# A change to a kernel

A Trainium2 kernel in Tile. Each change is traced through the code before it is run; then its result is given, and at the end why.

## The inputs

From the reference program:

~~~python
D_MODEL = 1024
BATCH = 1
SEQ = 2048
DEPTH = 1
D_PLE = 256
GRID_W = 64
D_NA = D_MODEL // 2
NA_HEADS = 8
NA_HEAD_DIM = D_NA // NA_HEADS
NA_WIN_H = 8
NA_WIN_W = 16
NA_QBLOCK_W = 16
NA_KBLOCK_W = 32
NA_BIAS_H = 2 * NA_WIN_H - 1
NA_BIAS_W = 2 * NA_WIN_W - 1
D_ML = D_MODEL - D_NA
ML_HEADS = 4
ML_HEAD_DIM = D_ML // ML_HEADS
ML_CONV = 5
ML_CHUNK = 128
N_GATES = 4 * ML_HEADS
D_IN = 3 * D_NA + 4 * D_ML + N_GATES
D_MIX = D_NA + D_ML
N_GROUPS = 4
EXPERTS_PER_GROUP = 8
N_EXPERTS = N_GROUPS * EXPERTS_PER_GROUP
TOP_K = 2
D_EXPERT = 512
MOE_BLOCK = 128
EPS = 1e-6
NEG_INF = -1e30
kernel_name = 'hybrid_na2d_mlstm_hmoe_encoder'
_drawn_inputs = setup_inputs
def setup_inputs(seed: int = 0) -> dict:
    key = jax.random.key(seed)
    ks = jax.random.split(key, 26)
    f32 = jnp.float32
    def nrm(k, shape, scale):
        return jax.random.normal(k, shape, f32) * scale
    def gain(k, shape):
        return 1.0 + nrm(k, shape, 0.02)
    f_bias = jnp.linspace(3.0, 6.0, ML_HEADS, dtype=f32)
    b_gate = jnp.concatenate([
        nrm(ks[2], (DEPTH, ML_HEADS), 0.1),
        f_bias + nrm(ks[3], (DEPTH, ML_HEADS), 0.1),
        nrm(ks[4], (DEPTH, ML_HEADS), 0.1),
        f_bias + nrm(ks[5], (DEPTH, ML_HEADS), 0.1)], axis=-1)
    return {
        'x': nrm(ks[0], (BATCH, SEQ, D_MODEL), 1.0),
        'p': nrm(ks[1], (DEPTH, BATCH, SEQ, D_PLE), 1.0),
        'w_in': nrm(ks[6], (DEPTH, D_MODEL, D_IN), D_MODEL ** -0.5),
        'b_gate': b_gate,
        'conv_w': nrm(ks[7], (DEPTH, ML_CONV, 2 * D_ML), ML_CONV ** -0.5),
        'conv_b': nrm(ks[8], (DEPTH, 2 * D_ML), 0.02),
        'rpb': nrm(ks[9], (DEPTH, NA_HEADS, NA_BIAS_H, NA_BIAS_W), 0.1),
        'g_na': gain(ks[10], (DEPTH, D_NA)),
        'g_ml': gain(ks[11], (DEPTH, D_ML)),
        'w_out': nrm(ks[12], (DEPTH, D_MIX, D_MODEL), D_MIX ** -0.5),
        'g_mix': gain(ks[13], (DEPTH, D_MODEL)),
        'g_moe': gain(ks[14], (DEPTH, D_MODEL)),
        'w_route_group': nrm(ks[15], (DEPTH, D_MODEL, N_GROUPS), D_MODEL ** -0.5),
        'b_route_group': nrm(ks[16], (DEPTH, N_GROUPS), 0.01),
        'w_route_expert': nrm(ks[17], (DEPTH, D_MODEL, N_EXPERTS), D_MODEL ** -0.5),
        'b_route_expert': nrm(ks[18], (DEPTH, N_EXPERTS), 0.01),
        'w_exp_gate': nrm(ks[19], (DEPTH, N_EXPERTS, D_MODEL, D_EXPERT), D_MODEL ** -0.5),
        'w_exp_up': nrm(ks[20], (DEPTH, N_EXPERTS, D_MODEL, D_EXPERT), D_MODEL ** -0.5),
        'w_exp_down': nrm(ks[21], (DEPTH, N_EXPERTS, D_EXPERT, D_MODEL), D_EXPERT ** -0.5),
        'g_ple': gain(ks[22], (DEPTH, D_MODEL)),
        'w_ple': nrm(ks[23], (DEPTH, D_PLE, D_MODEL), D_PLE ** -0.5),
        'w_ple_gate': nrm(ks[24], (DEPTH, D_MODEL, D_MODEL), D_MODEL ** -0.5),
        'g_final': gain(ks[25], (D_MODEL,)),
    }
def setup_inputs(seed=0):
    import zlib
    import numpy as np
    out = dict(_drawn_inputs(seed))
    spreads = {}
    factors = {'conv_b': 5.146,
     'g_na': 8.677,
     'g_ml': 16.028,
     'b_route_group': 29.642,
     'b_route_expert': 15.853,
     'g_ple': 64.0,
     'g_final': 7.855,
     'g_moe': 4.965}
    for name, (base, spread) in spreads.items():
        noise = np.random.default_rng([zlib.crc32(name.encode()), seed]).standard_normal(out[name].shape)
        drawn = base * np.exp(spread * noise) if base else spread * noise
        out[name] = jnp.asarray(drawn.astype(out[name].dtype))
    for name, factor in factors.items():
        out[name] = (out[name] * factor).astype(out[name].dtype)
    return out
~~~

## The kernel

This version passes the check below. Parts that the changes do not touch are left out, as marked.

~~~python
import math
from contextlib import ExitStack
import concourse.bass as bass
import concourse.tile as tile
from concourse import mybir
from concourse._compat import with_exitstack
F32 = mybir.dt.float32
R32 = mybir.dt.float32r
BF16 = mybir.dt.bfloat16
I32 = mybir.dt.int32
AF = mybir.ActivationFunctionType
OP = mybir.AluOpType
AX = mybir.AxisListType
PSUM = bass.MemoryType.PSUM
DRAM = bass.MemoryType.DRAM
S = 2048
D = 1024
EPS = 1e-6
NEG = -1e30
CONV = 5
def bcast_rows(ap, n, parts=128, off=0):
    return bass.AP(tensor=ap.tensor, offset=ap.offset + off, ap=[[0, parts], [1, n]])
# ... lines 23 to 29 left out
):
# ... lines 31 to 34 left out
    dpool = ctx.enter_context(tc.tile_pool(name="scratch", bufs=1, space=DRAM))
    cpool = ctx.enter_context(tc.tile_pool(name="consts", bufs=1))
    q_s = dpool.tile([8, 128, S], F32, name="q_s")
    kh_s = dpool.tile([8, 64, S], F32, name="kh_s")
    kl_s = dpool.tile([8, 64, S], F32, name="kl_s")
    v_s = dpool.tile([S, 512], F32, name="v_s")
    qk_s = dpool.tile([1024, S], F32, name="qk_s")
    vm_s = dpool.tile([S, 512], F32, name="vm_s")
    so_s = dpool.tile([S, 512], F32, name="so_s")
    N2, N3 = 10, 3
    NB = 32 + N2 + N3
    NOV = 26
    NT = NB + NOV
    y_s = dpool.tile([2 * S + NT * 128, D], F32, name="y_s")
    ji = cpool.tile([128, 128], I32, name="ji")
    nc.gpsimd.iota(ji, pattern=[[1, 128]], base=0, channel_multiplier=-1)
    ident = cpool.tile([128, 128], F32, name="ident")
    nc.vector.tensor_scalar(ident, ji, 0.0, None, op0=OP.is_equal)
    bg = cpool.tile([128, 16], F32, name="bg")
    nc.sync.dma_start(bg, bcast_rows(b_gate, 16))
    g_i = cpool.tile([128, 2, 4, 16], F32, name="g_i")
    g_f = cpool.tile([128, 2, 4, 16], F32, name="g_f")
    def tok(c):
        return slice(c * 128, c * 128 + 128)
    def rsqrt(pool, ss, n, w):
        v = pool.tile([128, w], F32, name="rs_v")
        nc.vector.tensor_scalar(v, ss, -0.5 / n, -0.5 * EPS, op0=OP.mult, op1=OP.add)
        ri = pool.tile([128, w], I32, name="rs_i")
        nc.vector.tensor_scalar(ri, v.bitcast(I32), 0x7fffffff, 1, op0=OP.bitwise_and, op1=OP.logical_shift_right)
        nc.vector.tensor_scalar(ri, ri, -1, 0x5f3759df - (1 << 22), op0=OP.mult, op1=OP.add)
        r = pool.tile([128, w], F32, name="rs_r")
        t = pool.tile([128, w], F32, name="rs_t")
# ... lines 67 to 76 left out
    def rms_scale(pool, src, n, sq):
        ss = pool.tile([128, 1], F32, name="ss")
        nc.scalar.activation(sq, src, AF.Square, accum_out=ss)
        return rsqrt(pool, ss, n, 1)
    def split(hi, lo, src, sc=1.0):
        nc.scalar.activation(hi, src, AF.Copy, scale=sc)
        if isinstance(sc, float) and sc == 1.0:
            nc.vector.tensor_tensor(lo, src, hi.bitcast(F32), op=OP.subtract)
        else:
            nc.vector.scalar_tensor_tensor(lo, src, sc, hi.bitcast(F32), op0=OP.mult, op1=OP.subtract)
    def sb(stack, name, bufs, side=None):
        return stack.enter_context(tc.tile_pool(name=name, bufs=bufs, side=side, reuse_waits="tile"))
    def psb(stack, name, bufs, side=None):
        return stack.enter_context(tc.tile_pool(name=name, bufs=bufs, space=PSUM, side=side, reuse_waits="tile"))
    RW = 1088
    rp_s = dpool.tile([8, 128, RW], F32, name="rp_s")
    yn_s = dpool.tile([S, 512], F32, name="yn_s")
    nm_s = dpool.tile([128, 128], F32, name="nm_s")
    wi_s = dpool.tile([128, 128], F32, name="wi_s")
    kn_s = dpool.tile([S, 512], F32, name="kn_s")
    cb_s = dpool.tile([16, 128, 516], F32, name="cb_s")
    h_s = dpool.tile([S, D], F32, name="h_s")
    t_s = dpool.tile([S, D], F32, name="t_s")
    ple_s = dpool.tile([S, D], F32, name="ple_s")
    KC0 = (0, 8, 24, 32)
    CT = (0, 1, 1, 2)
    RB = ((0, 0, 12, 0), (8, 4, 16, -4), (16, 12, 16, -4), (24, 20, 12, -4))
    u_c = cpool.tile([128, 8, 16], F32, name="u_c")
    ws_c = cpool.tile([128, 8, 16], F32, name="ws_c")
    gd_c = cpool.tile([128, 8, 16], F32, name="gd_c")
    dcb = cpool.tile([128, 8, 16], F32, name="dcb")
    logit = cpool.tile([128, 16, 36], F32, name="logit")
    rev = cpool.tile([128, 128], F32, name="rev")
    ones = cpool.tile([128, 128], F32, name="ones")
    def gate_prep(gp, gps):
        j2 = gp.tile([128, 128], I32, name="j2", tag="g_b")
# ... lines 113 to 115 left out
        def T(nm, tag=None):
            return gp.tile([128, 128], F32, name=nm, tag=tag or nm)
        def P(shape):
            return gps.tile(shape, F32, name="gps", tag="mm")
        def local(src, nm):
            ps = P([128, 128])
            v = src.rearrange("p d h c -> p (d h c)")
            nc.tensor.matmul(ps[0:64], v[:, 0:64], ident, start=True, stop=True)
            nc.tensor.matmul(ps[64:128], v[:, 64:128], rev, start=True, stop=True)
            t = T(nm)
            nc.vector.tensor_copy(t, ps)
            return t
# ... lines 128 to 150 left out
        cm = gp.tile([128, 1], F32, name="g_cm")
# ... lines 152 to 158 left out
        row = gp.tile([1, 2, 8, 16], F32, name="g_row")
        nc.vector.tensor_copy(row.rearrange("p a b c -> p a (b c)"), pr)
        mrow = gp.tile([1, 8, 17], F32, name="g_mr")
# ... lines 162 to 164 left out
        mp_ = gp.tile([1, 8, 16], F32, name="g_mp")
# ... lines 166 to 170 left out
        mc = gp.tile([128, 1], F32, name="g_mc")
        nc.vector.tensor_copy(mc, pc)
        M = T("g_M", "g_e")
# ... lines 174 to 190 left out
        def turned(src):
            ps = P([128, 128])
            nc.tensor.transpose(ps, src, ident)
            t = gp.tile([128, 128], F32, name="g_t", bufs=2)
            nc.vector.tensor_copy(t, ps)
            return t
# ... lines 197 to 211 left out
    def na_phase(wk, psc):
        v_r = v_s.rearrange("(r c) d -> r c d", c=64)
        qhs, kls = [], []
        for i in range(2):
            qhs.append(wk.tile([128, 512], R32, name=f"qh{i}", bufs=1))
            kls.append(wk.tile([128, 1280], R32, name=f"kl{i}", bufs=1))
            nc.gpsimd.dma_start(qhs[i][64:128, :], na_hot[i])
        gna = wk.tile([128, 512], F32, name="gna", bufs=1)
# ... lines 220 to 223 left out
        def prep(u):
# ... lines 225 to 229 left out
            if h % 4 == 0 and j == 0:
                vL = []
                for rg in range(5):
                    r_ = K0 + 4 * rg
                    vL.append([])
                    for cb in range(4):
                        t = wk.tile([128, 256], F32, name="vL", tag="vL", bufs=22)
# ... lines 237 to 240 left out
            if h % 4 == 0:
                cur["o"] = dict(cur["o"])
                cur["o"][j] = wk.tile([128, 4, 256], F32, name="o_all", bufs=3)
            if j == 0:
                kd = wk.tile([128, 1280], R32, name="kd")
# ... lines 246 to 251 left out
                bt = wk.tile([128, 528], F32, name="bt")
# ... lines 253 to 256 left out
            qt = wk.tile([128, 512], R32, name="qt")
# ... lines 258 to 260 left out
            mn = wk.tile([128, 4], F32, name="mn", bufs=3)
            sm = wk.tile([128, 4], F32, name="sm", bufs=3)
            return cur["k"] + (cur["v"], cur["o"][j], qt, qh, mn, sm)
        def score(u, cb, t):
# ... lines 265 to 271 left out
            sc = psc.tile([128, 512], F32, name="sc")
# ... lines 273 to 276 left out
            pt = wk.tile([128, 512], F32, name="pt", tag="pt", bufs=3)
# ... lines 278 to 283 left out
        def turn_p(u, cb, pt):
            pr, hg, h, j = units[u]
            nch = RB[pr * 2 + j][2] // 4
            tp = psc.tile([128, 4, 128], F32, name="tp")
            for c in range(nch):
                nc.tensor.transpose(tp[:, c, :], pt[:, c * 128:(c + 1) * 128], ident)
            pT = wk.tile([128, 4, 128], F32, name="pT")
            if cb % 2:
                nc.vector.tensor_copy(pT[:, :nch, :], tp[:, :nch, :])
            else:
                nc.scalar.activation(pT[:, :nch, :], tp[:, :nch, :], AF.Copy)
            return pT
        def weigh_v(u, cb, pT, t, po):
# ... lines 297 to 305 left out
            if cb == 3:
                rs = wk.tile([128, 4, 1], F32, name="rs")
# ... lines 308 to 311 left out
        def steps():
            T = {0: prep(0)}
            P, Q, O = {}, {}, {}
            n = len(units) * 4
            for i in range(n + 2):
# ... lines 317 to 325 left out
                if 2 <= i:
                    u, cb = divmod(i - 2, 4)
                    if cb == 0:
                        O[u] = psc.tile([128, 4, 64], F32, name="po", bufs=1)
# ... lines 330 to 332 left out
        def finish(o_all, r0, hg):
            ss = wk.tile([128, 4, 4], F32, name="ss_o")
            for cp in range(2):
                sq = wk.tile([128, 8, 64], F32, name="sq_o", tag="pt", bufs=3)
# ... lines 337 to 346 left out
            for cb in range(4):
                nc.gpsimd.dma_start(yv[r0:r0 + 8, cb * 16:cb * 16 + 16, hg * 256:hg * 256 + 256], o_all[:, cb, :])
        yv = yn_s.rearrange("(r c) d -> r c d", c=64)
        return steps()
    FILL = 8 * 512
    def drain(g):
        for _ in g:
            pass
    def pull(g, n=1):
        for _ in range(n):
            if next(g, self_) is self_:
                return False
        return True
# ... lines 360 to 362 left out
    with ExitStack() as ph:
        apool = sb(ph, "a_act", 2)
        epool = sb(ph, "a_ev", 2)
        pmm = psb(ph, "a_mm", 3)
        gml = epool.tile([128, 512], F32, name="gml", bufs=1)
        cw = epool.tile([128, CONV, 8], F32, name="cw", bufs=1)
        cb_ = epool.tile([128, 8], F32, name="cb_", bufs=1)
        tail = epool.tile([128, 8, 4], F32, name="tail", bufs=1)
        wpools = []
        def load_w(c0, w, sc=1.0):
            wpool = wpools[-1]
            pieces = []
            for k0 in range(0, 8, 2):
                raw = wpool.tile([128, 2, w], F32, name="w_raw", tag="w_raw", bufs=3)
                nc.sync.dma_start(raw, w_in[k0 * 128:(k0 + 2) * 128, c0:c0 + w].rearrange("(k p) c -> p k c", p=128))
                hi = wpool.tile([128, 2, w], R32, name="w_hi", tag="w_hi")
                lo = wpool.tile([128, 2, w], R32, name="w_lo", tag="w_lo")
                split(hi, lo, raw, sc)
                pieces.append((hi, lo))
            return pieces
        aT = {}
        def norm_block(xpool, ptp, b):
            hi = apool.tile([128, 8, 512], R32, name="a_hi", tag="a_hi")
            lo = apool.tile([128, 8, 512], R32, name="a_lo", tag="a_lo")
            aT[b] = (hi, lo)
            for t in range(4):
                r0 = b * 512 + t * 128
                xt = xpool.tile([128, D], F32, name="xt")
                nc.sync.dma_start(xt, x[r0:r0 + 128, :])
                xn = xpool.tile([128, D], F32, name="xn")
                r = rms_scale(xpool, xt, D, xn)
                nc.vector.scalar_tensor_tensor(xn, xt, r, gm, op0=OP.mult, op1=OP.mult)
                for k0 in (0, 4):
                    tp = ptp.tile([128, 4, 128], F32, name="tp")
                    for k in range(4):
                        nc.tensor.transpose(tp[:, k, :], xn[:, (k0 + k) * 128:(k0 + k + 1) * 128], ident)
                    split(hi[:, k0:k0 + 4, t * 128:(t + 1) * 128], lo[:, k0:k0 + 4, t * 128:(t + 1) * 128], tp)
        def group(ps, pairs):
            n = len(pairs)
            cols, c = 0, ps.shape[1]
            for i, (l_, r_) in enumerate(pairs):
                nc.tensor.matmul(ps, l_, r_, start=(i == 0), stop=(i == n - 1))
                cols += c
                if cols >= FILL and i < n - 1:
                    cols = 0
                    yield
        def col_group(W, ct, b):
            hi, lo = aT[b]
            ps = pmm.tile([128, 512], F32, name="mm")
            sl = slice(ct * 128, ct * 128 + 128)
            pairs = []
            for k in range(8):
                wh, wl = (w_[:, k % 2, sl] for w_ in W[k // 2])
                pairs += [(wh, hi[:, k, :]), (wh, lo[:, k, :]), (wl, hi[:, k, :])]
            yield from group(ps, pairs)
            return ps
        def row_group(W, w, b, t):
            hi, lo = aT[b]
            ps = pmm.tile([128, 512], F32, name="mm")
            sl = slice(t * 128, t * 128 + 128)
            pairs = []
            for k in range(8):
                wh, wl = (w_[:, k % 2, :w] for w_ in W[k // 2])
                pairs += [(hi[:, k, sl], wh), (hi[:, k, sl], wl), (lo[:, k, sl], wh)]
            yield from group(ps[:, :w], pairs)
            return ps
        def do_qk(W, u, b, pool, is_k):
            for ct in range(2):
                h0 = u * 4 + ct * 2
                ps = yield from col_group(W, ct, b)
                eh = pool.tile([128, 512], R32, name="eh")
                el = pool.tile([128, 512], R32, name="el")
                if is_k:
                    split(eh, el, ps)
                else:
                    perm = "p (c i j) -> p i c j"
                    split(eh.rearrange(perm, c=4, i=8), el.rearrange(perm, c=4, i=8),
                          ps.rearrange("p (i c j) -> p i c j", c=4, i=8))
                tk = slice(b * 512, b * 512 + 512)
                for j in range(2):
                    pr = slice(j * 64, j * 64 + 64)
                    dh, dl = (kh_s[h0 + j], kl_s[h0 + j]) if is_k else (q_s[h0 + j, 0:64], q_s[h0 + j, 64:128])
                    nc.scalar.dma_start(dh[:, tk], eh.bitcast(F32)[pr])
                    nc.gpsimd.dma_start(dl[:, tk], el.bitcast(F32)[pr])
                yield
        def do_v(W, u, b):
            for t in range(4):
                ps = yield from row_group(W, 256, b, t)
                ev = epool.tile([128, 512], F32, name="ev")
                nc.scalar.activation(ev[:, :256], ps[:, :256], AF.Copy)
                r0 = b * 512 + t * 128
                nc.scalar.dma_start(v_s[r0:r0 + 128, u * 256:u * 256 + 256], ev[:, :256])
                yield
        def do_vog(W, u, b):
            c0 = u * 260
            for t in range(4):
                ps = yield from row_group(W, 260, b, t)
                ev = epool.tile([128, 512], F32, name="ev")
# ... lines 461 to 479 left out
        held = []
        def natural_k(left=0):
            while len(held) > left:
                h, t0, n, acc = held.pop(0)
                for j0 in (0, 512):
                    m = min(n - j0, 512)
                    if m <= 0:
                        continue
                    full, rest = divmod(m, 128)
                    tp = pmm.tile([128, 4, 128], F32, name="mm")
                    kt = epool.tile([128, 4, 128], F32, name="ev")
                    for j in range(0, m, 128):
                        w = min(128, m - j)
                        nc.tensor.transpose(tp[0:w, j // 128, :], acc[:, j0 + j:j0 + j + w], ident)
                    hs = slice(h * 128, h * 128 + 128)
                    r0 = t0 + j0
                    if full:
                        nc.scalar.activation(kt[:, :full, :], tp[:, :full, :], AF.Copy)
                        nc.scalar.dma_start(kn_s[r0:r0 + full * 128, hs].rearrange("(j p) e -> p j e", p=128),
                                            kt[:, :full, :])
                    if rest:
                        nc.scalar.activation(kt[0:rest, full, :], tp[0:rest, full, :], AF.Copy)
                        nc.scalar.dma_start(kn_s[r0 + full * 128:r0 + m, hs], kt[0:rest, full, :])
        def do_mqk(W, u, b):
            for ct in range(2):
                c = u * 2 + ct
                z = epool.tile([128, 520], F32, name="z")
# ... lines 507 to 520 left out
                acc = epool.tile([128, 520], F32, name="acc")
# ... lines 522 to 532 left out
                if c >= 4:
                    held.append((c - 4, t0, n, acc))
                yield
        with ExitStack() as p0:
            wpools.append(sb(p0, "a_w0", 8))
            xpool = sb(p0, "a_x", 2)
            ptp = psb(p0, "a_tp", 2)
            gm = xpool.tile([128, D], F32, name="gm", bufs=1)
            nc.sync.dma_start(gm, bcast_rows(g_mix, D))
            def unit(kind, u):
                if kind == "q":
                    return load_w(u * 256, 256, 0.125), lambda W, b: do_qk(W, u, b, xpool, False)
                if kind == "k":
                    return load_w(512 + u * 256, 256), lambda W, b: do_qk(W, u, b, xpool, True)
                if kind == "v":
                    return load_w(1024 + u * 256, 256), lambda W, b: do_v(W, u, b)
                if kind == "g":
                    return load_w(2560 + u * 260, 260), lambda W, b: do_vog(W, u, b)
                return load_w(1536 + u * 256, 256), lambda W, b: do_mqk(W, u, b)
            def run(units, blocks):
                us = [unit(*u) for u in units]
                for b in blocks:
                    for W, f in us:
                        drain(f(W, b))
            def late(units, blocks):
                us = [unit(*units[0])]
                for i in range(len(units)):
                    if i + 1 < len(units):
                        us.append(unit(*units[i + 1]))
                    W, f = us[i]
                    for b in blocks:
                        yield from f(W, b)
            norm_block(xpool, ptp, 0)
            Wq = unit("q", 0)
            norm_block(xpool, ptp, 1)
            nc.sync.dma_start(gml, bcast_rows(g_ml, 512))
            for j in range(CONV):
# ... lines 570 to 573 left out
            rt = xpool.tile([8, 26, 32], F32, name="xt")
            nc.vector.memset(rt, 0.0)
            nc.sync.dma_start(rt[:, 5:20, 0:31], rpb[0])
            for i in range(8):
                nc.sync.dma_start(bass.AP(tensor=rp_s.tensor, offset=rp_s.offset + i * (16 * RW + 32),
                                          ap=[[128 * RW, 8], [RW + 1, 16], [1, 832]]),
                                  rt.rearrange("h (o a) b -> h o (a b)", o=1).to_broadcast([8, 16, 832]))
            for b in (0, 1):
                drain(Wq[1](Wq[0], b))
            for u in (("q", 1), ("k", 0), ("k", 1), ("v", 0), ("v", 1), ("g", 0), ("g", 1), ("g", 2), ("g", 3),
                      ("m", 0), ("m", 1)):
                run([u], (0, 1))
            run([("m", 2), ("m", 3)], (0, 1))
            natural_k()
            norm_block(xpool, ptp, 2)
            norm_block(xpool, ptp, 3)
            run([("q", 0), ("q", 1)], (2, 3))
            for u in (("k", 0), ("k", 1), ("v", 0), ("v", 1)):
                run([u], (2, 3))
        gw = sb(ph, "g_w", 1)
        wpools.append(sb(ph, "a_w1", 6))
        nas = na_phase(sb(na, "n_w", 2, "right"), psb(na, "n_sc", 2, "right"))
        with tc.manual_schedule(engines={mybir.EngineType.PE}):
            fill = late([("g", 3), ("g", 0), ("g", 1), ("g", 2)] + [("m", u) for u in (2, 3, 0, 1)], (2, 3))
            gate = gate_prep(gw, pmm)
            n = 0
            while pull(fill):
# ... lines 601 to 603 left out
                n += 1
            drain(gate)
            natural_k()
    if stop <= 2:
        return
    w1 = cpool.tile([128, 16], F32, name="w1")
    w2 = cpool.tile([128, 16], F32, name="w2")
    lcs = ExitStack()
    lc = sb(lcs, "l_c", 1)
    with ExitStack() as ph:
        lw = sb(ph, "l_w", 2)
        pqk = psb(ph, "l_qk", 1)
        pst = psb(ph, "l_st", 2)
        io = lc.tile([128, 128], F32, name="io")
        nc.gpsimd.iota(io, pattern=[[1, 128]], base=0, channel_multiplier=0, allow_small_or_imprecise_dtypes=True)
        oh1 = lc.tile([128, 16, 32], F32, name="oh1")
        oh2 = lc.tile([128, 16, 32], F32, name="oh2")
        mk = []
        for d, op in ((0, OP.is_lt), (1, OP.is_gt)):
            m = lc.tile([128, 1, 128], F32, name=f"mk{d}")
            nc.vector.tensor_scalar(m[:, 0, :], ji, 0.0, NEG, op0=op, op1=OP.mult)
            mk.append(m.to_broadcast([128, 4, 128]))
        gmo = lc.tile([128, D], F32, name="gmo")
        nc.sync.dma_start(gmo, bcast_rows(g_moe, D))
        wr = lc.tile([128, 8, 36], F32, name="wr")
        nc.sync.dma_start(wr[:, :, 0:4], w_route_group[0].rearrange("(k p) g -> p k g", p=128))
        nc.sync.dma_start(wr[:, :, 4:36], w_route_expert[0].rearrange("(k p) g -> p k g", p=128))
        gmc = lc.tile([128, 8], F32, name="gmc")
# ... lines 632 to 634 left out
        def load_vm(c):
            v1 = lw.tile([128, 4, 129], F32, name="v1", bufs=3)
            nc.sync.dma_start(v1[:, :, 0:128], vm_s[tok(c), :].rearrange("p (h e) -> p h e", h=4))
            nc.vector.memset(v1[:, :, 128:129], 1.0)
            return v1
        def weigh(d, cc, v1, act=False):
            vw = lw.tile([128, 4, 129], F32, name="vw")
            if act:
                for h in range(4):
                    nc.scalar.activation(vw[:, h, :], v1[:, h, :], AF.Copy, scale=ws_c[:, d * 4 + h, cc:cc + 1])
                return vw
            wv = ws_c[:, d * 4:d * 4 + 4, cc:cc + 1]
            nc.gpsimd.tensor_tensor(vw, v1, wv.to_broadcast([128, 4, 129]), op=OP.mult)
            return vw
        def new_state(d, cc, C, Cn, kn, vw, hps=(0, 1)):
            for hp in hps:
                st = pst.tile([128, 2, 129], F32, name="st")
                for j in range(2):
                    h = hp * 2 + j
                    nc.tensor.matmul(st[:, j, :], kn[:, h, :], vw[:, h, :], start=True, stop=True)
                for j in range(2):
                    h = hp * 2 + j
                    nc.vector.scalar_tensor_tensor(Cn[:, h, :], C[:, h, :], dcb[:, d * 4 + h, cc:cc + 1], st[:, j, :],
                                                   op0=OP.mult, op1=OP.add)
        def state():
            return lw.tile([128, 4, 129], F32, name="Cn", tag="C", bufs=3)
        def zero_state():
            C = state()
            nc.vector.memset(C, 0.0)
            return C
        def load_kn(c):
            kn = lw.tile([128, 4, 128], F32, name="kn", bufs=3)
            nc.sync.dma_start(kn, kn_s[tok(c), :].rearrange("p (h e) -> p h e", h=4))
            return kn
        def scores(c):
            qT = lw.tile([128, 4, 128], F32, name="qT")
            nc.sync.dma_start(qT, qv[:, 0:4, tok(c)])
            kT = lw.tile([128, 4, 128], F32, name="kT")
            nc.sync.dma_start(kT, qv[:, 4:8, tok(c)])
            qk = pqk.tile([128, 4, 128], F32, name="qk")
# ... lines 675 to 677 left out
            for d in range(2):
                cc = c if d == 0 else 15 - c
                bc = lw.tile([128, 4, 128], F32, name="bc")
                nc.sync.dma_start(bc, bass.AP(tensor=nm_s.tensor, offset=nm_s.offset + (d * 64 + cc) * 128,
                                              ap=[[0, 128], [2048, 4], [1, 128]]))
                qw = lw.tile([128, 4, 128], F32, name="qw", bufs=4)
# ... lines 684 to 687 left out
                E = lw.tile([128, 4, 128], F32, name="E", bufs=4)
# ... lines 689 to 693 left out
        def sides(c):
            v1 = load_vm(c)
            Cb = lw.tile([128, 4, 129], F32, name="Cb")
            nc.sync.dma_start(Cb, cb_s[c].rearrange("p (h e) -> p h e", h=4))
            kn = load_kn(c)
            so = lw.tile([128, 4, 128], F32, name="so")
            nc.sync.dma_start(so, so_s[tok(c), :].rearrange("p (h e) -> p h e", h=4))
            return v1, Cb, kn, so
        with tc.manual_schedule(engines={mybir.EngineType.PE}):
            s0, s1, s2, s3 = {}, {}, {}, {}
            C = zero_state()
            ld = {c: (load_kn(c), load_vm(c)) for c in (15, 14, 13)}
            pull(nas, 6)
            for c in range(15, -1, -1):
# ... lines 708 to 710 left out
                if c:
# ... lines 712 to 718 left out
                    C = Cn
# ... lines 720 to 726 left out
        for k in range(8):
            raw = lw.tile([128, D], F32, name="wo_raw", tag="tT", bufs=1)
            nc.sync.dma_start(raw, w_out[0, k * 128:(k + 1) * 128, :])
            hi = wopool.tile([128, D], R32, name="wo_hi", bufs=8)
            lo = wopool.tile([128, D], R32, name="wo_lo", bufs=8)
# ... lines 732 to 736 left out
        def mix(c, d, hf, Eq, v1, Cd):
            cc = c if d == 0 else 15 - c
            E, qw = Eq
            dn = lw.tile([128, 4], F32, name="dn")
            for hp_ in range(2):
                nd = pnd.tile([128, 2, 129], F32, name="nd", tag="nd")
# ... lines 743 to 759 left out
        def head_norm(hf, so):
            ss = lw.tile([128, 4], F32, name="ss_m")
            sq = lw.tile([128, 128], F32, name="sq_m", bufs=1)
            for h in range(4):
                nc.scalar.activation(sq, hf[:, h, :], AF.Square, accum_out=ss[:, h:h + 1])
            r = rsqrt(lw, ss, 128, 4)
            for h in range(4):
                nc.vector.scalar_tensor_tensor(hf[:, h, :], hf[:, h, :], r[:, h:h + 1], so[:, h, :],
                                               op0=OP.mult, op1=OP.mult)
        def turn(c, hf):
            yn = lw.tile([128, 512], F32, name="yn")
            nc.sync.dma_start(yn, yn_s[tok(c), :])
            yh = lw.tile([128, 8, 128], R32, name="yh")
            yl = lw.tile([128, 8, 128], R32, name="yl")
            for k0 in (0, 4):
                ty = pmm.tile([128, 4, 128], F32, name="mm")
                for j in range(4):
                    src = yn[:, j * 128:j * 128 + 128] if k0 == 0 else hf[:, j, :]
                    nc.tensor.transpose(ty[:, j, :], src, ident)
                split(yh[:, k0:k0 + 4, :], yl[:, k0:k0 + 4, :], ty)
            return yh, yl
        def project(c2, yh, yl, hx):
            ps = pmm.tile([128, 512], F32, name="mm")
            cs = slice(c2 * 512, c2 * 512 + 512)
            m = 0
            for k in range(8):
                for a_, w_ in ((yh, his[k]), (yh, los[k]), (yl, his[k])):
                    nc.tensor.matmul(ps, a_[:, k, :], w_[:, cs], start=(m == 0), stop=(m == 23))
                    m += 1
            nc.vector.tensor_tensor(hx[:, cs], ps, hx[:, cs], op=OP.add)
        def norm_t(c, hx):
            nc.gpsimd.dma_start(h_s[tok(c), :], hx)
            tn = lw.tile([128, D], F32, name="tn")
            r = rms_scale(lw, hx, D, tn)
            nc.vector.scalar_tensor_tensor(tn, hx, r, gmo, op0=OP.mult, op1=OP.mult)
            nc.gpsimd.dma_start(t_s[tok(c), :], tn)
            return hx, r
        def turn_t(hx):
            tT = lw.tile([128, 8, 128], F32, name="tT", bufs=1)
            for k0 in (0, 4):
                tp = pmm.tile([128, 4, 128], F32, name="mm")
                for k in range(4):
                    nc.tensor.transpose(tp[:, k, :], hx[:, (k0 + k) * 128:(k0 + k + 1) * 128], ident)
                nc.scalar.activation(tT[:, k0:k0 + 4, :], tp, AF.Copy)
            return tT
        def route(c, tT, r):
            lg = pmm.tile([128, 36], F32, name="mm")
            for k in range(8):
                nc.tensor.matmul(lg, tT[:, k, :], wr[:, k, :], start=(k == 0), stop=(k == 7))
            nc.vector.tensor_scalar(logit[:, c, :], lg, r, None, op0=OP.mult)
        br = lc.tile([128, 36], F32, name="br")
        nc.sync.dma_start(br[:, 0:4], bcast_rows(b_route_group, 4))
        nc.sync.dma_start(br[:, 4:36], bcast_rows(b_route_expert, 32))
        el = lc.tile([128, 16, 32], F32, name="el")
        el2 = lc.tile([128, 16, 32], F32, name="el2")
        oh = lc.tile([128, 16, 32], BF16, name="oh")
        gl = lc.tile([128, 16, 4], F32, name="gl")
        og = lc.tile([128, 16, 4], F32, name="og")
        sm = [lc.tile([128, 16], F32, name=f"sm{j}") for j in range(6)]
        def tt(o, a, b_, op):
            nc.vector.tensor_tensor(o, a, b_, op=op)
        def be(ap, n=32, c=16):
            return ap.rearrange("p (o e) -> p o e", o=1).to_broadcast([128, c, n])
# ... lines 823 to 825 left out
            def b3(ap, n):
                return ap[:, cc].rearrange("p (c o) -> p c o", o=1).to_broadcast([128, nb, n])
            def red(o, src, op):
                nc.vector.tensor_reduce(o[:, cc], src[:, cc], axis=AX.X, op=op)
            def first_max(m, ix, eq, src, n):
                e_ = eq[:, cc]
                red(m, src, OP.max)
                tt(e_, src[:, cc], b3(m, n), OP.is_lt)
                nc.vector.scalar_tensor_tensor(e_, e_, 1000.0, be(io[:, 0:n], n, nb), op0=OP.mult, op1=OP.add)
                red(ix, eq, OP.min)
                tt(e_, be(io[:, 0:n], n, nb), b3(ix, n), OP.is_equal)
# ... lines 837 to 865 left out
        C = zero_state()
        with tc.manual_schedule(engines={mybir.EngineType.PE}):
            for i in range(1, 20):
                c1, c2, c3, c4 = i - 1, i - 2, i - 3, i - 4
                if 0 <= c1 < 16:
                    Eqs, (v1, Cb, kn, so) = s0.pop(c1)
                    hf = lw.tile([128, 4, 128], F32, name="hf")
# ... lines 873 to 877 left out
                    if c1 < 15:
                        new_state(0, c1, C, Cn, kn, vw, (1,))
                        C = Cn
# ... lines 881 to 885 left out
                if 0 <= c3 < 16:
                    yh, yl = s2.pop(c3)
                    hx = lw.tile([128, D], F32, name="hx")
# ... lines 889 to 905 left out
    idx = cpool.tile([128, NT], I32, name="idx")
    dst = cpool.tile([128, NT], I32, name="dst")
    eid = cpool.tile([1, 32], I32, name="eid")
    oid = cpool.tile([1, NOV], I32, name="oid")
    novr = cpool.tile([1, 1], I32, name="novr")
    with ExitStack() as ph:
# ... lines 912 to 915 left out
        def rt3(nm, n=32):
            return rp.tile([128, 16, n], F32, name=nm)
        vcol = rp.tile([128, 32], F32, name="vcol")
        nc.gpsimd.iota(vcol, pattern=[[128, 32]], base=1, channel_multiplier=1, allow_small_or_imprecise_dtypes=True)
        dump = rp.tile([128, NT], F32, name="dump")
        nc.gpsimd.iota(dump, pattern=[[128, NT]], base=2 * S + 1, channel_multiplier=1,
                       allow_small_or_imprecise_dtypes=True)
        tri = rp.tile([128, 128], BF16, name="tri")
        nc.vector.tensor_scalar(tri, ji, 0.0, -1.0, op0=OP.is_le, op1=OP.mult)
        fresh = rp.tile([128, 32, 16], F32, name="fresh")
        nc.vector.memset(fresh, 1.0)
        nc.vector.memset(fresh[:, :, 0:1], 0.0)
        oneb = rp.tile([128, 128], BF16, name="oneb")
# ... lines 929 to 931 left out
        tb = rps.tile([128, 16, 32], F32, name="tb")
        nc.tensor.matmul(tb.rearrange("p c e -> p (c e)"), oneb, ohv, start=True, stop=True)
        px = rps.tile([128, 16, 32], F32, name="px")
        nc.tensor.matmul(px.rearrange("p c e -> p (c e)"), tri, ohv, start=True, stop=True)
        pre = rp.tile([128, 32, 16], F32, name="pre")
        tbe = rp.tile([128, 32, 16], F32, name="tbe")
# ... lines 938 to 943 left out
        def r1(nm):
            return rp.tile([128, 32], F32, name=nm)
        key = r1("key")
        nc.vector.scalar_tensor_tensor(key, cnt, 32.0, io[:, 0:32], op0=OP.mult, op1=OP.subtract)
        cmpm = rp.tile([128, 32, 32], F32, name="cmpm")
# ... lines 949 to 966 left out
        ovi = rp.tile([128, 32], I32, name="ovi")
# ... lines 968 to 983 left out
        ecol = rp.tile([32, 2], F32, name="ecol")
# ... lines 985 to 987 left out
        def by_rank(col, row, op, hi_, o_):
            pc = rps.tile([32, 32], F32, name="pc")
            nc.tensor.matmul(pc[:, 0:1], row[0:1, :], ones[0:1, 0:1], start=True, stop=True)
            rc = rp.tile([32, 1], F32, name="rc", bufs=2)
            nc.vector.tensor_copy(rc, pc[:, 0:1])
            em = rp.tile([32, 32], F32, name="em", bufs=2)
            nc.vector.tensor_scalar(em, io[0:32, 0:32], rc, None, op0=op)
            pe_ = rps.tile([32, 32], F32, name="pc")
            nc.tensor.matmul(pe_[0:1, :], ecol[:, col:col + 1], em, start=True, stop=True)
            nc.vector.tensor_scalar(o_, pe_[0:1, 0:hi_], 31.0, None, op0=OP.min)
# ... lines 998 to 1000 left out
        pix = rps.tile([128, NT], F32, name="pix")
        n = 0
        iom = io[:, 0:NT]
        for kk, o_ in enumerate((oh1, oh2)):
            tt(o_, o_, sl, OP.mult)
            sf = rp.tile([128, 16], F32, name=f"sf{kk}")
            nc.vector.tensor_reduce(sf, o_, axis=AX.X, op=OP.add)
            bi = rp.tile([128, 16], I32, name=f"bi{kk}")
            nc.vector.tensor_copy(bi, sf)
            nc.vector.tensor_scalar(bi, bi, 7, None, op0=OP.arith_shift_right)
            bf = rp.tile([128, 16], F32, name=f"bf{kk}")
            nc.vector.tensor_copy(bf, bi)
            of = rp.tile([128, 16], F32, name=f"of{kk}")
            nc.vector.scalar_tensor_tensor(of, bf, -128.0, sf, op0=OP.mult, op1=OP.add)
            for c in range(16):
                oo = rp.tile([128, 128], F32, name="oo", bufs=16)
                (nc.gpsimd if c % 3 == 2 else nc.vector).tensor_scalar(oo, io, of[:, c:c + 1], None, op0=OP.is_equal)
                ob = rp.tile([128, NT], F32, name="ob", bufs=16)
# ... lines 1019 to 1022 left out
        ixs = rp.tile([128, NT], F32, name="ixs")
# ... lines 1024 to 1029 left out
        wpr = pp.tile([128, 2, D], F32, name="wpr", bufs=1)
        nc.sync.dma_start(wpr, w_ple[0].rearrange("(k p) c -> p k c", p=128))
        wph = pp.tile([128, 2, D], R32, name="wph", bufs=1)
        wpl = pp.tile([128, 2, D], R32, name="wpl", bufs=1)
        split(wph, wpl, wpr)
        for c in range(12):
            pt = pp.tile([128, 256], F32, name="pt_p")
            nc.sync.dma_start(pt, p[0, 0, tok(c), :])
            tp = pps.tile([128, 2, 128], F32, name="ptp")
            for k in range(2):
                nc.tensor.transpose(tp[:, k, :], pt[:, k * 128:k * 128 + 128], ident)
            th = pp.tile([128, 2, 128], R32, name="pth")
            tl = pp.tile([128, 2, 128], R32, name="ptl")
            split(th, tl, tp)
            po = pp.tile([128, D], F32, name="po_p")
            for c2 in range(2):
                ps = pps.tile([128, 512], F32, name="pmm")
# ... lines 1047 to 1057 left out
    with ExitStack() as ph:
        NPC = 14
        wp = ph.enter_context(tc.tile_pool(name="m_w", reuse_waits="tile", bufs=NPC))
        pgu = ph.enter_context(tc.tile_pool(name="m_gu", reuse_waits="tile", bufs=4, space=PSUM))
        ptr = ph.enter_context(tc.tile_pool(name="m_tr", reuse_waits="tile", bufs=2, space=PSUM))
        py = ph.enter_context(tc.tile_pool(name="m_y", reuse_waits="tile", bufs=2, space=PSUM))
        def wide():
            return wp.tile([128, D], F32, name="yo", tag="yo", bufs=3)
        wide()
        gpl = wp.tile([128, 8], F32, name="gpl", bufs=1)
        nc.sync.dma_start(gpl, g_ple.rearrange("o (k p) -> p (o k)", p=128))
        def piece(src, sc=1.0):
            raw = wp.tile([128, D], F32, name="m_raw", tag="m_raw", bufs=4)
            nc.sync.dma_start(raw.rearrange("p (k c) -> p k c", k=src.shape[1]), src)
            hi = wp.tile([128, D], R32, name="m_hi", tag="m_hi")
            lo = wp.tile([128, D], R32, name="m_lo", tag="m_lo")
            split(hi, lo, raw, sc)
            return hi, lo
        def pieces(w_, ev, k0=0, k1=4):
            rows = w_.shape[2] // 4
            return [piece(w_[0, bass.ds(ev, 1), k * rows:(k + 1) * rows, :]
                          .rearrange("o (k p) f -> p (o k) f", p=128)) for k in range(k0, k1)]
        def turn_in(pool, src, n, nm, bufs, out_):
            hi = pool.tile([128, n, 128], R32, name=nm + "h", bufs=bufs)
            lo = pool.tile([128, n, 128], R32, name=nm + "l", bufs=bufs)
            out_.append((hi, lo))
            for k0 in range(0, n, 4):
                tp = ptr.tile([128, 4, 128], F32, name="tr")
                for k in range(4):
                    nc.tensor.transpose(tp[:, k, :], src[:, (k0 + k) * 128:(k0 + k + 1) * 128], ident)
                split(hi[:, k0:k0 + 4, :], lo[:, k0:k0 + 4, :], tp)
                yield
        def transposed(pool, src, n, nm, bufs):
            out_ = []
            drain(turn_in(pool, src, n, nm, bufs, out_))
            return out_[0]
        def prod(pairs, wts, w, c0, q0=0, q1=8):
            per = D // w
            n = per * len(wts)
            for q, (wh, wl) in list(enumerate(wts))[q0:q1]:
                for ps, hi, lo in pairs:
                    for kk in range(per):
                        k = q * per + kk
                        o = kk * w + c0
                        for i, (a_, w_) in enumerate(((hi, wh), (hi, wl), (lo, wh))):
                            nc.tensor.matmul(ps, a_[:, k, :], w_[:, o:o + 512], start=(k == 0 and i == 0),
                                             stop=(k == n - 1 and i == 2))
        with tc.tile_pool(name="m_x", reuse_waits="tile", bufs=2) as mp:
            scat = []
            def gather(ixs_):
                xgs = []
                for ix in ixs_:
                    xg = mp.tile([128, D], F32, name="xg", bufs=3)
                    nc.gpsimd.indirect_dma_start(out=xg, out_offset=None, in_=t_s,
                                                 in_offset=bass.IndirectOffsetOnAxis(ap=ix, axis=0))
                    xgs.append(xg)
                return xgs
            def turn_x(xgs, out_):
                for xg in xgs:
                    yield from turn_in(mp, xg, 8, "x", 4, out_)
            def banks(xs):
                return [(pgu.tile([128, 512], F32, name="gu"), xh, xl) for xh, xl in xs]
            def silu(gs_):
                hss = []
                for ps, _, _ in gs_:
                    hs = mp.tile([128, 512], F32, name="hs", bufs=3)
                    nc.scalar.activation(hs, ps, AF.Silu)
                    hss.append(hs)
                return hss
            def gated(hss, us):
                for hs, (ps, _, _) in zip(hss, us):
                    nc.vector.tensor_tensor(hs, ps, hs, op=OP.mult)
            def turn_h(hs):
                return transposed(mp, hs, 4, "h", 2)
            def down(h_, weights, ds_, side=None, again=False):
                hh, hl = h_
                yo = wide()
                for c2 in range(2):
                    if side:
                        pull(side)
                    ps_y = py.tile([128, 512], F32, name="py")
# ... lines 1139 to 1152 left out
            def slots(r):
                b0 = r + min(r, N2) + min(r, N3)
                return [b0 + j for j in range(1 + (r < N2) + (r < N3))]
            def fetch(r):
                return gather([idx[:, bk:bk + 1] for bk in slots(r)])
# ... lines 1158 to 1161 left out
            with tc.For_i(0, nov) as j:
                oe = mp.tile([1, 1], I32, name="oe")
                nc.vector.tensor_copy(oe, oid[0:1, bass.ds(j, 1)])
                ov_ = nc.sync.value_load(oe[0:1, 0:1], min_val=0, max_val=31)
                ox = mp.tile([128, 1], I32, name="ox")
                nc.vector.tensor_copy(ox, idx[:, bass.ds(j + NB, 1)])
                od = mp.tile([128, 1], I32, name="od")
# ... lines 1169 to 1178 left out
            def ple_tile(t):
                yo = wide()
                xh, xl = xs[0]
                for c2 in range(2):
                    ps = pgu.tile([128, 512], F32, name="gu")
                    prod([(ps, xh[:, 2 * t:2 * t + 2, :], xl[:, 2 * t:2 * t + 2, :])], wpe, 1024, c2 * 512)
                    nc.scalar.activation(yo[:, c2 * 512:c2 * 512 + 512], ps, AF.Copy)
                nc.scalar.dma_start(ple_s[tok(12 + t), :], yo)
            with tc.manual_schedule(engines={mybir.EngineType.PE}):
# ... lines 1188 to 1190 left out
                for n, r in enumerate(order + [None]):
                    if r is not None:
# ... lines 1193 to 1199 left out
                        else:
                            pg = mp.tile([128, D], F32, name="xg", bufs=3)
# ... lines 1202 to 1242 left out
        ep = ph.enter_context(tc.tile_pool(name="e_x", reuse_waits="tile", bufs=2))
        es = sb(ph, "e_s", 4)
        gfi = ep.tile([128, D], F32, name="gfi", bufs=1)
# ... lines 1246 to 1248 left out
        def ple_in(c):
            h = ep.tile([128, D], F32, name="h2", bufs=4)
            nc.sync.dma_start(h, h_s[tok(c), :])
            for r0, w_ in ((0, w1), (S, w2)):
                yg = ep.tile([128, D], F32, name="yg", bufs=3)
                nc.sync.dma_start(yg, y_s[r0 + c * 128:r0 + c * 128 + 128, :])
                nc.vector.scalar_tensor_tensor(h, yg, w_[:, c:c + 1], h, op0=OP.mult, op1=OP.add)
            return h, rms_scale(es, h, D, yg)
        def ple_half(nn, r, n_, c2):
            ps = pgu.tile([128, 512], F32, name="gu")
            prod([(ps,) + nn], wg, 1024, c2 * 512)
            nc.scalar.activation(n_[:, c2 * 512:c2 * 512 + 512], ps, AF.Sigmoid, scale=r)
        def ple_out(c, h, n_):
            pl = ep.tile([128, D], F32, name="pl")
            nc.sync.dma_start(pl, ple_s[tok(c), :])
            nc.vector.tensor_tensor(n_, n_, pl, op=OP.mult)
            nc.gpsimd.tensor_tensor(h, h, n_, op=OP.add)
            r = rms_scale(es, h, D, n_)
            if c < 14:
                nc.scalar.activation(n_, h, AF.Copy, scale=r)
                nc.gpsimd.tensor_tensor(n_, n_, gfi, op=OP.mult)
            else:
                nc.vector.scalar_tensor_tensor(n_, h, r, gfi, op0=OP.mult, op1=OP.mult)
            nc.gpsimd.dma_start(out[tok(c), :], n_)
# ... lines 1273 to 1287 left out
_INS = ['x', 'p', 'w_in', 'b_gate', 'conv_w', 'conv_b', 'rpb', 'g_na', 'g_ml', 'w_out', 'g_mix', 'g_moe',
# ... lines 1289 to 1309 left out
def host_arrays(inputs):
    import numpy as np
    arrays = {n: np.ascontiguousarray(inputs[n]) for n in _INS}
    arrays['na_hot'], arrays['na_bad'] = _na_consts()
    return arrays
def kernel(**inputs):
# ... lines 1316 to 1319 left out
    for name, a in host_arrays(inputs).items():
        arrays[f"in_{name}_dram"] = a
        args.append(nc.dram_tensor(f"in_{name}_dram", a.shape, mybir.dt.from_np(a.dtype), kind="ExternalInput").ap())
    args.append(nc.dram_tensor("out_0_dram", (1, S, D), F32, kind="ExternalOutput").ap())
# ... lines 1324 to 1328 left out
~~~

## The check

Each version is built for the chip and then run in the instruction-level simulator with its race detector on. The run must end, and the outputs must be finite and agree with the reference within bounds. A version can fail by a data race, a semaphore race, a deadlock, NaN or inf, wrong values, a read of memory that it has not written, or a refusal by the build. The simulator fills memory that was never written with NaN and refuses most reads of bytes that still belong to an earlier tile. Tile gives a tile its slot at its first write; tiles of one tag take their slots in the order in which the code first writes them, while other ready work may be reordered; a deadlock over slots is found when the kernel is built.

## Change 1, to the kernel above

~~~diff
--- before.py
+++ after.py
@@ -381,22 +381,26 @@
                 pieces.append((hi, lo))
             return pieces
         aT = {}
+        def norm_tile(xpool, ptp, b, t):
+            if t == 0:
+                aT[b] = tuple(apool.tile([128, 8, 512], R32, name=n_, tag=n_) for n_ in ("a_hi", "a_lo"))
+            hi, lo = aT[b]
+            r0 = b * 512 + t * 128
+            xt = xpool.tile([128, D], F32, name="xt", bufs=3)
+            nc.sync.dma_start(xt, x[r0:r0 + 128, :])
+            xn = xpool.tile([128, D], F32, name="xn")
+            if r0 == 0:
+                nc.sync.dma_start(gm, bcast_rows(g_mix, D))
+            r = rms_scale(xpool, xt, D, xn)
+            nc.vector.scalar_tensor_tensor(xn, xt, r, gm, op0=OP.mult, op1=OP.mult)
+            for k0 in (0, 4):
+                tp = ptp.tile([128, 4, 128], F32, name="tp")
+                for k in range(4):
+                    nc.tensor.transpose(tp[:, k, :], xn[:, (k0 + k) * 128:(k0 + k + 1) * 128], ident)
+                split(hi[:, k0:k0 + 4, t * 128:(t + 1) * 128], lo[:, k0:k0 + 4, t * 128:(t + 1) * 128], tp)
         def norm_block(xpool, ptp, b):
-            hi = apool.tile([128, 8, 512], R32, name="a_hi", tag="a_hi")
-            lo = apool.tile([128, 8, 512], R32, name="a_lo", tag="a_lo")
-            aT[b] = (hi, lo)
             for t in range(4):
-                r0 = b * 512 + t * 128
-                xt = xpool.tile([128, D], F32, name="xt")
-                nc.sync.dma_start(xt, x[r0:r0 + 128, :])
-                xn = xpool.tile([128, D], F32, name="xn")
-                r = rms_scale(xpool, xt, D, xn)
-                nc.vector.scalar_tensor_tensor(xn, xt, r, gm, op0=OP.mult, op1=OP.mult)
-                for k0 in (0, 4):
-                    tp = ptp.tile([128, 4, 128], F32, name="tp")
-                    for k in range(4):
-                        nc.tensor.transpose(tp[:, k, :], xn[:, (k0 + k) * 128:(k0 + k + 1) * 128], ident)
-                    split(hi[:, k0:k0 + 4, t * 128:(t + 1) * 128], lo[:, k0:k0 + 4, t * 128:(t + 1) * 128], tp)
+                norm_tile(xpool, ptp, b, t)
         def group(ps, pairs):
             n = len(pairs)
             cols, c = 0, ps.shape[1]
@@ -445,8 +449,8 @@
                     nc.scalar.dma_start(dh[:, tk], eh.bitcast(F32)[pr])
                     nc.gpsimd.dma_start(dl[:, tk], el.bitcast(F32)[pr])
                 yield
-        def do_v(W, u, b):
-            for t in range(4):
+        def do_v(W, u, b, ts=range(4)):
+            for t in ts:
                 ps = yield from row_group(W, 256, b, t)
                 ev = epool.tile([128, 512], F32, name="ev")
                 nc.scalar.activation(ev[:, :256], ps[:, :256], AF.Copy)
@@ -534,11 +538,10 @@
                     held.append((c - 4, t0, n, acc))
                 yield
         with ExitStack() as p0:
-            wpools.append(sb(p0, "a_w0", 8))
+            wpools.append(sb(p0, "a_w0", 12))
             xpool = sb(p0, "a_x", 2)
             ptp = psb(p0, "a_tp", 2)
             gm = xpool.tile([128, D], F32, name="gm", bufs=1)
-            nc.sync.dma_start(gm, bcast_rows(g_mix, D))
             def unit(kind, u):
                 if kind == "q":
                     return load_w(u * 256, 256, 0.125), lambda W, b: do_qk(W, u, b, xpool, False)
@@ -562,28 +565,35 @@
                     W, f = us[i]
                     for b in blocks:
                         yield from f(W, b)
-            norm_block(xpool, ptp, 0)
+            norm_tile(xpool, ptp, 0, 0)
+            Wv = [unit("v", 0)[0], unit("v", 1)[0]]
+            for t in range(4):
+                if t:
+                    norm_tile(xpool, ptp, 0, t)
+                for u in range(2):
+                    drain(do_v(Wv[u], u, 0, (t,)))
             Wq = unit("q", 0)
             norm_block(xpool, ptp, 1)
+            drain(Wq[1](Wq[0], 0))
+            for u in range(2):
+                drain(do_v(Wv[u], u, 1))
+            drain(Wq[1](Wq[0], 1))
             nc.sync.dma_start(gml, bcast_rows(g_ml, 512))
             for j in range(CONV):
                 nc.sync.dma_start(cw[:, j, :], conv_w[0, j].rearrange("(c p) -> p c", p=128))
             nc.sync.dma_start(cb_, conv_b[0].rearrange("(c p) -> p c", p=128))
             for t_ in (gml, cw, cb_):
                 nc.vector.tensor_scalar(t_, t_, 0.5, None, op0=OP.mult)
-            rt = xpool.tile([8, 26, 32], F32, name="xt")
+            rt = xpool.tile([8, 26, 32], F32, name="xt", bufs=3)
             nc.vector.memset(rt, 0.0)
             nc.sync.dma_start(rt[:, 5:20, 0:31], rpb[0])
             for i in range(8):
                 nc.sync.dma_start(bass.AP(tensor=rp_s.tensor, offset=rp_s.offset + i * (16 * RW + 32),
                                           ap=[[128 * RW, 8], [RW + 1, 16], [1, 832]]),
                                   rt.rearrange("h (o a) b -> h o (a b)", o=1).to_broadcast([8, 16, 832]))
-            for b in (0, 1):
-                drain(Wq[1](Wq[0], b))
-            for u in (("q", 1), ("k", 0), ("k", 1), ("v", 0), ("v", 1), ("g", 0), ("g", 1), ("g", 2), ("g", 3),
-                      ("m", 0), ("m", 1)):
+            for u in (("q", 1), ("k", 0), ("k", 1), ("m", 0), ("m", 1), ("m", 2), ("m", 3), ("g", 0), ("g", 1)):
                 run([u], (0, 1))
-            run([("m", 2), ("m", 3)], (0, 1))
+            run([("g", 2), ("g", 3)], (0, 1))
             natural_k()
             norm_block(xpool, ptp, 2)
             norm_block(xpool, ptp, 3)
~~~

### Trace

1. The diff, hunk by hunk.
 - `norm_tile(xpool, ptp, b, t)` is the old loop body. It creates `a_hi`/`a_lo` at `t == 0`, gives `xt` `bufs=3`, and issues the `gm` load when `r0 == 0`. `norm_block` calls it four times.
 - `do_v` gains `ts=range(4)`.
 - Pool `a_w0` goes from 8 to 12 bufs, touching tags `w_hi` and `w_lo`. The early `gm` DMA is removed.
 - The prologue becomes: norm tile 0, load v0 and v1, then v per tile for block 0, load q0, norm block 1, q0 on block 0, v on block 1, q0 on block 1. The constants and `rt` (`bufs=3`) come after that.
 - The run list drops v0/v1 for blocks 0 and 1, and puts all m units before the g units. `g 2` and `g 3` now form the joint run.

2. Is `gm` written before its first read? `norm_tile(xpool, ptp, 0, 0)` has `r0 = 0`, so `nc.sync.dma_start(gm, bcast_rows(g_mix, D))` is traced before `nc.vector.scalar_tensor_tensor(xn, xt, r, gm, ...)`. The other 15 calls have `r0` from 128 to 1920 and only read it. `gm` is a closure variable assigned inside `with ExitStack() as p0` before the first call. The DMA follows the creation of `xn` but does not touch it. Tile places the wait between DMA and reader. Closed.

3. `aT`. For b=0, t=0 a tuple of two tiles `[128, 8, 512]` R32 is stored under tags `a_hi` and `a_lo`; t=1..3 fetch it by `hi, lo = aT[b]`. `norm_block(…, 1)` starts at t=0, so `aT[1]` exists before t=1. Blocks 2 and 3 take the two slots of blocks 0 and 1. The last matmuls that read `aT[0]` and `aT[1]` are in `run([("g", 2), ("g", 3)], (0, 1))`, written before `norm_block(xpool, ptp, 2)`. `natural_k` reads `acc`, not `aT`. So no live reader follows the reuse.

4. Does the v product read unwritten columns of block 0? The trip with t=0 calls `do_v(Wv[u], u, 0, (0,))`, and `row_group` uses `sl = slice(0, 128)`, reading `hi[:, k, 0:128]` for k=0..7. `split(hi[:, k0:k0 + 4, 0:128], ...)` with k0=0 and 4 has written all eight k. At t=1, `norm_tile` writes columns 128..255 and `do_v` reads just those. At t=3 it is 384..511. The write for t+1 after the read for t concerns disjoint columns, so even with no added order nothing conflicts. Each matmul group still has 24 pairs with `start` at the first and `stop` at the last, in its own `mm` tile.

5. Weight slots, tags `w_hi`/`w_lo`, 12 each. `unit("v", 0)[0]` takes slots 0–3, `unit("v", 1)[0]` 4–7, and `unit("q", 0)` 8–11. All 12 are live at once, none is reused. Would 8 have failed? Yes, which accounts for the growth. The 13th piece belongs to q1 in `run`. Its slot waits for readers of `Wv[0]`, the last of which is in `drain(do_v(Wv[0], 0, 1))`, written earlier and dependent on nothing from q1. From then on each run holds 4 or 8 pieces: `run([("g", 2), ("g", 3)], ...)` holds 8, as does the pair of q units for blocks 2 and 3. `w_raw` has 3 slots and each raw is consumed by its own `split` at once. No cycle.

6. `xt` slots. Every creation in the tag, `rt` included, now says `bufs=3`, so the tag has a single count. Creations 0..7 are the eight norm tiles of blocks 0 and 1, and number 8 is `rt`. Its slot's previous tile is number 5, whose readers (the Square and the `scalar_tensor_tensor`) are traced earlier. `rt` gets `memset` over its whole shape before the DMA into `rt[:, 5:20, 0:31]`. Numbers 9 and on, in block 2, wait for the eight `rp_s` DMAs, which need nothing later.

7. Space in `p0`, bytes per partition.
 - Constants, all of `cpool`: about 8,500.
 - `a_act`: 2 × 2 × 16,384 = 65,536.
 - `a_w0`: 3 × 2,080 + 24 × 2,080 = 56,160.
 - `a_x`: xt 12,288, xn 8,192, gm 4,096, eh/el 8,192, small ones about 320, giving 33,088.
 - `a_ev`, printed tiles: 2,368 + ev 4,096 + z 4,160 + acc 4,160 = 14,784.
 - The sum is about 178,100. The Trainium skill's SBUF page gives about 208 KiB usable (212,992), so some 34,900 are left for tiles in the left-out lines of `do_vog` and `do_mqk`. `g_w`, `a_w1` and `n_w` are opened after the `p0` block ends. The growth itself is 16,640 + 4,096 = 20,736. The unseen tiles cannot be added exactly, but the gap equals about eight double-buffered 520-wide tiles. PSUM: `a_mm` 3 banks and `a_tp` 2, unchanged.

8. Coverage of outputs for blocks 0 and 1. q0: `Wq[1](Wq[0], 0)` and `(…, 1)`. q1, k0 and k1: run list. v0/v1: block 0 rows 0..511 in four trips of 128, block 1 by the default `ts`, columns `u * 256`. m0..m3 and g0..g3 are each named once. Blocks 2 and 3 keep q, k and v in `run` and g, m in `late`. So `v_s`, `vm_s`, `so_s`, `kn_s` lose no rows through the reordering.

9. Constants for m and g. `gml`, `cw` and `cb_` are loaded and halved before the run list, hence before the first m or g unit. The v and q units use none of them in their printed lines.

10. m before g: does a held `acc` get into trouble? `held.append((c - 4, t0, n, acc))` happens for c=4..7, eight times over blocks 0 and 1, with two `acc` slots. `do_mqk` is partly left out, so the call that bounds `held` is not visible. So how many entries are pending after m3 cannot be counted on the printed lines. Previously `natural_k()` followed directly; now g0..g3 intervene. The printed g lines create `mm` and `ev` tiles, not `acc`, so a pending `acc` stays in its slot and is read by `natural_k()` after g3. The rest of `do_vog` is left out; the printed part shows no claim on `acc` or call of `natural_k`. The next `acc` comes in `late`, after `held` is emptied.

11. Does the split of the joint m2/m3 run alter values? Each unit still sees block 0 then block 1, and `tail` is `[128, 8, 4]`, a place for each c. m0, m1, m2, m3 in turn keep this order per channel. `late` then goes on with blocks 2 and 3. The g units take t in the same order per unit. Apart from `held` (step 10), nothing printed carries state between units.

12. Neighbours and legality. `name=n_, tag=n_` yields the earlier names. PE transposes write `tp`, ScalarE and VectorE read PSUM, DMAs go between SBUF and DRAM; no new operand kind appears. `xn`'s slots rotate as before.

13. Weighing. No certain fault was met. The riskiest new access is the read of `acc` by `natural_k()` after four g units; it is closed on the printed lines by g creating only `mm` and `ev`. Second is the 12-slot weight window, closed by 4 + 4 + 4 pieces with every v reader written before q1 loads. Residual doubt lies in unseen `do_vog` tiles and in the space margin. The forecast is that the version passes.

Verdict before the run: it passes the check (chance of passing: 90 in 100).

### Result

The version passed the check.

## Why change 1 passed

A near version deadlocked:

~~~text
DeadlockException: Deadlock detected!
Tile w_raw_540 (needed by I-541, InstDMACopy from kernel.py::377) is waiting for a slot of tag 'w_raw' (without tag= or offset=, a tile's tag is its name) of pool 'a_w0' (bufs=3); all of that tag's slots are held by w_raw_522, w_raw_528, w_raw_534.
Tile w_hi_524 (needed by I-526, InstActivation from kernel.py::82) is waiting for a slot of tag 'w_hi' (without tag= or offset=, a tile's tag is its name) of pool 'a_w0' (bufs=8); all of that tag's slots are held by w_hi_153, w_hi_159, w_hi_165, w_hi_171, w_hi_177, w_hi_183, w_hi_189, w_hi_195.
[cut]
~~~

From that version to this one:

~~~diff
--- before.py
+++ after.py
@@ -539,5 +539,5 @@
                 yield
         with ExitStack() as p0:
-            wpools.append(sb(p0, "a_w0", 8))
+            wpools.append(sb(p0, "a_w0", 12))
             xpool = sb(p0, "a_x", 2)
             ptp = psb(p0, "a_tp", 2)
~~~

The place most likely to break is the new prologue. `Wv = [unit("v", 0)[0], unit("v", 1)[0]]` keeps four pieces each alive until the `do_v(Wv[u], u, 1)` drains. `Wq = unit("q", 0)` adds four more, and `drain(Wq[1](Wq[0], 0))` is written before those drains. So 4 + 4 + 4 = 12 `w_hi` and 12 `w_lo` tiles are live together, and `wpools.append(sb(p0, "a_w0", 12))` gives exactly that.

With 8 the message lists eight holders of `w_hi`, from `w_hi_153` to `w_hi_195`: the two v units. `w_hi_524`, likely q0's first piece, waits for one. Those are freed only by v on block 1. Its `mm` tiles come after those of q0 on block 0 in the same tag, and q0 needs `w_hi_524`. That closes the cycle; its `mm` leg is inferred from code order, as the message is cut. The `w_raw` wait follows from it: `w_raw_522`, `w_raw_528` and `w_raw_534` wait for `split`.

The rule, from the check's text and the message, is that a tile needs a free slot of its tag at first write, and tiles of one tag are first written in code order. The kernel before the change used 8 safely: q0 alone was held there, and each later `run` had at most eight pieces.

The near version has no program to reach a chip.

The trace in hindsight. The forecast was right. Step 5 decided it: it counted slots 0–3, 4–7 and 8–11 and said 8 would fail, though it did not spell out the cycle through the `mm` tag order. Step 6 is false in "Numbers 9 and on, in block 2, wait for the eight `rp_s` DMAs": with three slots, 9 and 10 can take those of 6 and 7 while `rt`, number 8, holds its own. The pass settles the space margin of step 7, where the left-out lines could not be counted, and, for the simulator, the held `acc` of step 10, which rested on left-out parts of `do_vog` and `do_mqk`.

To carry over. When a reordering keeps several weight units alive past the load of another, count the pieces of each tag held at once, and check whether the use that frees them is written after work that needs the new pieces.
